# A change to a kernel

A Trainium2 kernel in raw Bass. Each change is traced through the code before it is run; then its result is given, and at the end why.

## The inputs

From the reference program:

~~~python
D_MODEL = 1024
BATCH = 1
SEQ = 512
DEPTH = 2
GRID_W = 64
CTX_LEN = 256
N_MIXERS = 4
ROPE_BASE = 10000.0
NORM_EPS = 1e-6
NEG_INF = -1e30
Q_BLOCK = 128
NA_HEADS = 16
NA_HEAD_DIM = D_MODEL // NA_HEADS
NA_WIN_ROWS = 8
NA_WIN_COLS = 16
RW_HEAD = 64
RW_HEADS = D_MODEL // RW_HEAD
RW_DECAY_LORA = 64
RW_ICLR_LORA = 64
RW_GATE_LORA = 128
RW_GN_EPS = 64e-5
MLA_HEADS = 16
MLA_Q_RANK = 384
MLA_KV_RANK = 256
MLA_NOPE = 64
MLA_ROPE = 32
MLA_V = 64
SWA_Q_HEADS = 16
SWA_KV_HEADS = 4
SWA_GROUP = SWA_Q_HEADS // SWA_KV_HEADS
SWA_HEAD_DIM = 64
SWA_WINDOW = 128
N_EXPERTS = 16
EC_CAPACITY = 2
D_FF_EXPERT = 1024
N_BRANCHES = 4
BRANCH_WIDTH = 256
HEAD_DIM = 64
N_HEADS = BRANCH_WIDTH // HEAD_DIM
N_IDX_HEADS = 4
IDX_DIM = 32
TOPK_MAX = 256
CONV_WIDTH = 3
CHUNK = 128
N_GROUPS = 4
GROUP_DIM = BRANCH_WIDTH // N_GROUPS
PLE_DIM = 256
ROPE_THETA = 10000.0
EPS = 1e-6
IDX_W_SCALE = (N_IDX_HEADS * IDX_DIM) ** -0.5
IN_COLS = sum(IN_SPLITS)
_first_inputs = second_inputs
def setup_inputs(seed=0):
    out = dict(first_inputs(seed))
    for name, value in second_inputs(seed + 1).items():
        if name != "x":
            out[name + "_2"] = value
    return out
def setup_inputs(seed=0):
    import zlib
    import numpy as np
    out = dict(_drawn_inputs(seed))
    spreads = {}
    factors = {'na_q_g': 5.042, 'na_k_g': 4.19, 'rw_w1': 2.711, 'rw_w2': 2.807, 'rw_ln_b': 7.849}
    for name, (base, spread) in spreads.items():
        noise = np.random.default_rng([zlib.crc32(name.encode()), seed]).standard_normal(out[name].shape)
        drawn = base * np.exp(spread * noise) if base else spread * noise
        out[name] = jnp.asarray(drawn.astype(out[name].dtype))
    for name, factor in factors.items():
        out[name] = (out[name] * factor).astype(out[name].dtype)
    return out
~~~

## The kernel

This version passes the check below. Parts that the changes do not touch are left out, as marked.

~~~python
import itertools
from contextlib import ExitStack
import concourse.bass as bass
import numpy as np
from concourse import mybir
from concourse.alu_op_type import AluOpType as ALU
F32 = mybir.dt.float32
I32 = mybir.dt.int32
F32R = mybir.dt.float32r
ACT = mybir.ActivationFunctionType
AX = mybir.AxisListType.X
MUL, ADD, SUB, MAX = ALU.mult, ALU.add, ALU.subtract, ALU.max
# ... lines 13 to 95 left out
        before, self.empty[b] = self.empty[b], emptied
# ... lines 97 to 240 left out
def pe_turns(P, e, key, sources, *emptied):
# ... lines 242 to 245 left out
    for j, s in enumerate(sources):
# ... lines 247 to 249 left out
def pe_dense(P, e, stage, ring, loads, groups, lhs, emptied, nk=8, widths=None):
    for n, i in enumerate(loads):
# ... lines 252 to 265 left out
def norm_act(P, e, stage, x, junk, ss, chunks):
    for i, c in enumerate(chunks):
# ... lines 268 to 360 left out
def na_norm(P, I, xs, ring, hT, W):
# ... lines 362 to 417 left out
    def act(e):
# ... lines 419 to 435 left out
        for k in range(4, 8):
            for s, (a, b) in enumerate(((0, 512), (512, 768))):
                act_modulate(P, e, hT[:, k, a:b], hT[:, k, a:b], 0, 0, k, s).then_inc(*P.act.inc())
        P.end('na_norm', P.act)
    def dve(e):
# ... lines 441 to 465 left out
        for k in range(4):
            for s, (a, b) in enumerate(((0, 512), (512, 768))):
# ... lines 468 to 483 left out
    def sp(e):
        xv = xs[0].rearrange("(c p) n -> p c n", p=128)
        for i, src in enumerate((xv[:, 0:2], xv[:, 2:4], xs[1].rearrange("(c p) n -> p c n", p=128))):
            e.dma_start(x[:, 2 * i:2 * i + 2, :], src).then_inc(*s_x[i].inc('na'))
        for m, i in enumerate(loads):
# ... lines 489 to 494 left out
def na_qkv(P, I, mod, first, rest, W, hT, hTr, qT, kT, v, cs):
# ... lines 496 to 544 left out
    def act(e):
# ... lines 546 to 554 left out
        for u, (n, g) in enumerate(units):
# ... lines 556 to 573 left out
    def dve(e):
# ... lines 575 to 585 left out
        for u, (n, g) in enumerate(units):
# ... lines 587 to 629 left out
def na_attend(P, I, ring, held, O, qT, kT, v, oT):
# ... lines 631 to 667 left out
    def pe(e):
# ... lines 669 to 697 left out
        def weigh(u, p, i):
# ... lines 699 to 703 left out
            for j, ch in enumerate(chunks[i]):
# ... lines 705 to 913 left out
def moe_route(P, I, l, xs, x, cap, name, before, order, stored, chunks, nch, H, late, xinT, affT, posn, pix, bcc, posr, wslot, idr):
# ... lines 915 to 945 left out
    def pe(e):
        fence(P, e, before)
        cut = lambda ch, k: x[:, ch, braid(k)]
# ... lines 949 to 958 left out
        for s, sp_ in enumerate(spans):
# ... lines 960 to 989 left out
        for gi, (s, ch, e0, ne, cp) in enumerate(groups):
# ... lines 991 to 1011 left out
    def act(e):
# ... lines 1013 to 1023 left out
        for s, sp_ in enumerate(spans):
# ... lines 1025 to 1031 left out
        for gi, (s, ch, e0, ne, cp) in enumerate(groups):
# ... lines 1033 to 1037 left out
    def dve(e):
# ... lines 1039 to 1079 left out
        for gi, (s, ch, e0, ne, cp) in enumerate(groups):
# ... lines 1081 to 1136 left out
def moe_plan(order, nch):
# ... lines 1138 to 1156 left out
    def keep(ex):
        plan.append(('keep', ex))
        yield
        for g, group in enumerate(GROUPS):
# ... lines 1161 to 1164 left out
    for what, ex in order:
# ... lines 1166 to 1182 left out
def moe_experts(P, I, l, mod, srcs, acc, name, chunks, nch, H, late, xinT, affT, posn, pix, bcc, posr, wslot, idr):
# ... lines 1184 to 1454 left out
    def sp(e):
        u = H.nr
        for what, *a in plan:
            for _ in range(2 if what == 'tokens' else 1 if what == 'latents' and not two else 0):
# ... lines 1459 to 1462 left out
                if u == H.nr + 1:
# ... lines 1464 to 1472 left out
                    for s, (src, ch) in enumerate(zip(srcs, chunks)):
# ... lines 1474 to 1535 left out
        cut = lambda c, k: x[:, c, k * 128:(k + 1) * 128]
# ... lines 1537 to 1602 left out
def rw_project(P, I, acc, ready, xl, ring, hT, pv, stay, th, la, S, vd, gd, kk):
# ... lines 1604 to 1622 left out
    def pe(e):
        fence(P, e, 'rw_norm')
        for n, w, spans, dst in feats:
            for hs in range(2):
                i = R[2 * n + hs]
                W = ring.tile(i)
                for kf in range(4):
                    for si, (a, b) in enumerate(spans):
# ... lines 1631 to 1642 left out
        def sums(kf):
            e.wait_ge(*s_pair.at('rw'))
            e.wait_ge(*P.act.at('kksq', kf))
            for si, (a, b) in enumerate(BOTH):
# ... lines 1647 to 1650 left out
        for n, i in enumerate(R[4:6]):
# ... lines 1652 to 1663 left out
        for n, w, dst, fn in loras:
            for si, (a, b) in enumerate(BOTH):
# ... lines 1666 to 1687 left out
    def act(e):
# ... lines 1689 to 1697 left out
        for n, w, spans, dst in feats:
            for fe in range(8):
                if m >= 2:
                    e.wait_ge(*s_ev[m % 2].at('ev', m - 2))
                for si, (a, b) in enumerate(spans):
# ... lines 1703 to 1732 left out
        for n, w, dst, fn in loras:
            if n == 4:
                still(5)
            for si, (a, b) in enumerate(BOTH):
# ... lines 1737 to 1746 left out
    def dve(e):
# ... lines 1748 to 1760 left out
        def keys():
# ... lines 1762 to 1764 left out
            for kfs in (range(4), range(4, 8)):
                for kf in kfs:
                    e.wait_ge(*P.pe.at('kkn', kf, 1))
                    for si, (a, b) in enumerate(BOTH):
# ... lines 1769 to 1811 left out
    def sp(e):
        for i, (w, nk) in enumerate((('rw_w_k', 8), ('rw_w_r', 8), ('rw_w_v', 8), ('rw_g2', 1))):
# ... lines 1814 to 1829 left out
def rw_features(P, I, mod, ring, S, F, Tm, Ad, th, la, pv, Lm, bon, kk):
# ... lines 1831 to 1879 left out
    def pe(e):
# ... lines 1881 to 1885 left out
        def A(n, kf, z):
            for si, (a, b) in enumerate(BOTH):
# ... lines 1888 to 1926 left out
    def act(e):
        fence(P, e, 'rw_project', *stored)
        def A(n, kf, z):
            if n >= 2:
                e.wait_ge(*P.dve.at('decay', n - 2))
            for j, dst in ((0, lw[:, n % 2, :]), (1, ia[:, n % 3, :])):
# ... lines 1933 to 1935 left out
                for si, (a, b) in enumerate(BOTH):
# ... lines 1937 to 2137 left out
                e.wait_ge(*P.pe.at('rw_y', c, half))
                e.tensor_reduce(m[:, 8 * half:8 * half + 8], hv(P.bank('rw_y', c, half)), AX, ADD).then_inc(*P.dve.inc())
            e.wait_ge(*P.dve.last())
            e.tensor_scalar(m, m, 1.0 / 64, None, MUL).then_inc(*P.dve.inc())
            e.wait_ge(*P.dve.last())
            for half in range(2):
                e.tensor_tensor(hv(y[:, 512 * half:512 * half + 512]), hv(P.bank('rw_y', c, half)),
                                m[:, 8 * half:8 * half + 8].unsqueeze(2).to_broadcast([128, 8, 64]), SUB).then_inc(*P.dve.inc())
            P.dve.name('ycentred', c)
        if what == 'var':
            e.wait_ge(*P.act.at('ysq', c))
            e.tensor_reduce(r, hv(self.y[:, 5, :]), AX, ADD).then_inc(*P.dve.inc('yss', c))
        if what == 'scale':
            e.wait_ge(*P.pool.at('yrs', c))
            e.wait_ge(*P.dve.at('ycentred', c))
            e.tensor_tensor(hv(y), hv(y), b16(r), MUL).then_inc(*P.dve.inc())
            e.wait_ge(*self.s_lg.at('readout'))
            for row, how in ((4, MUL), (5, ADD)):
                e.wait_ge(*P.dve.last())
                e.tensor_tensor(y, y, self.V[:, row, :], how).then_inc(*P.dve.inc('scaled', c) if row == 5 else P.dve.inc())
        if what == 'mix':
            e.wait_ge(*P.dve.at('scaled', c))
            e.wait_ge(*P.pool.at('bonus', c))
            e.tensor_tensor(y, y, self.V[:, c, :], ADD).then_inc(*P.dve.inc())
            e.wait_ge(*self.s_g.at('readout'))
            e.wait_ge(*P.dve.last())
            e.tensor_tensor(y, y, self.g[c], MUL).then_inc(*P.dve.inc('readout', c))
        if what == 'turn':
            e.wait_ge(*P.pe.at('rw_oT', c, 0))
            e.tensor_copy(self.V[:, c, 0:512], P.bank('rw_oT', c, 0)).then_inc(*P.dve.inc('rw_oT', c, 0))
    def pool(self, e, what, c):
        P = self.P
        if what == 'mean':
            e.wait_ge(*P.pe.at('recur', self.last(c)))
            e.tensor_tensor(self.hv(self.V[:, c, :]), self.hv(self.V[:, c, :]), self.b16(self.bon[:, c, :]), MUL).then_inc(*P.pool.inc('bonus', c))
        if what == 'var':
            r = self.st[:, c, 1, :]
            e.wait_ge(*P.dve.at('yss', c))
            pool_rstd(P, e, r, r, 64, 64e-5, 'yrs', c)
    def sp(self, e, what, c):
        P = self.P
        if what == 'turn':
            e.wait_ge(*P.pe.at('rw_oT', c, 1))
            e.wait_ge(*P.sig("rwxl_out").at('rw'))
            e.dma_start(self.y[:, c, :], self.xl[c * 128:c * 128 + 128, :]).then_inc(*self.s_x[c].inc('residual'))
    def rows(self, e):
        P, I = self.P, self.I
        e.wait_ge(*P.pe.at('recur', 7))
        e.dma_start(self.V[:, 4, :], bc(I['rw_ln_g'][0])).then_inc(*self.s_lg.inc())
        e.dma_start(self.V[:, 5, :], bc(I['rw_ln_b'][0])).then_inc(*self.s_lg.inc('readout'))
        e.wait_ge(*P.dve.at('row', 185))
        for z in range(2):
            e.wait_ge(*P.sig(f"td{z}_out").at('td', 5))
        for c in (1, 2, 3, 0):
            e.dma_start(self.g[c], self.gd[c * 128:c * 128 + 128, :]).then_inc(*self.s_g.inc())
        self.s_g.name('readout')
def rw_scan_order(const, load, load_t, gram, blocks, level, recur, solve, read, rows_in):
    rows = iter(range(187))
    reads = iter(READ)
    def some(k):
        for u in itertools.islice(rows, k):
            solve(u)
    some(31)
    const()
    load(0)
    load(1)
    gram(0)
    for what in 'xvy':
        recur(0, what)
    blocks(0)
    some(1)
    load_t(0)
    for i in range(4):
        level(0, i)
    load_t(1)
    for q in range(24):
        if q + 2 < 24:
            load(q + 2)
        if q + 1 < 24:
            blocks(q + 1)
# ... lines 2218 to 2224 stand in the diff
            some(k)
            if q >= 20:
                for r in itertools.islice(reads, 1):
                    read(*r)
        if q + 2 < 24:
            load_t(q + 2)
        if q in (4, 16):
            rows_in(q)
def rw_scan(P, I, ring, F, Tm, Ad, Td, vd, Lm, acc, V, sa, sT, R):
    d = ExitStack()
    y, dt_ = acc[:, 0:4], acc[:, 4].rearrange("p (a b n) -> p a b n", a=2, b=2)
    main = P.sb([128, 2, 512], name="main", ctx=d)
    emm = P.sb([128, 2, 8, 6], name="emm", ctx=d)
    St = P.sb([128, 2, 8, 64], name="St", ctx=d)
    fm_ = P.sb([128, 2, 4, 4, 128], name="fm", ctx=d)
    tm2 = P.sb([128, 2, 2, 512], name="tm", ctx=d)
    lent = [ring.load((P.pe, 'recur', 23)) for _ in range(3)]
    loads = [by_products(P, ring) for _ in range(2)]
    spare = [ring.whole(i).rearrange("p a b -> p (a b)") for i in lent]
    GG = [P.sb([128, 8, 512], name="GG", ctx=d)[:], ring.whole(lent[0])]
    fm = [fm_[:, 0], fm_[:, 1], spare[1][:, 0:2048].rearrange("p (a b c) -> p a b c", a=4, b=4)]
    tm_ = [tm2[:, 0], tm2[:, 1], spare[1][:, 2048:3072].rearrange("p (a b) -> p a b", a=2)]
    TZ = [P.sb([128, 2, 2, 512], name="TZ", ctx=d)[:], spare[2][:, 0:2048].rearrange("p (a b c) -> p a b c", a=2, b=2)]
    Q = P.sb([128, 2, 512], name="Q", ctx=d)
    XU = P.sb([128, 2, 512], name="XU", ctx=d)
    spr = P.sb([128, 31 * 31], name="spr", ctx=d)
    s_c, s_v = P.sig("rwconst_in"), P.sig("rwv_in")
    s_f, s_t, s_d = [P.sig(f"f{i}_out") for i in range(3)], [P.sig(f"t{i}_out") for i in range(3)], [P.sig(f"dg{i}_out") for i in range(2)]
    square = lambda i: acc[:, i, :].rearrange("p (a b) -> p a b", a=32)
    A_of, T_of = (lambda n: sa[:, n % 2] if n else square(5)), (lambda n: sT[:, n % 2] if n else square(3))
    stored = [(s, 'all') for s in s_f + s_t + s_d] + [(P.sig(f"gate1{w}_out"), 'gate', 1, w) for w in range(2)]
    s_item = [P.sig(f"item{i}_in") for i in range(3)]
    s_sa = [P.sig(f"sa{i}_in") for i in range(2)]
    s_td = [P.sig(f"td{z}_out") for z in range(2)]
    s_dt = [P.sig(f"dt{i}_in") for i in range(2)]
    items = [(n, z, hg) for n in range(6) for z in range(2) for hg in range(2)]
    chunk = lambda q: ORDER[items[q][1]][items[q][0]]
    lat = lambda q: chunk(q) < 4
    hd = lambda X, h: X[64 * (h % 2):64 * (h % 2) + 64, h // 2, :]
    sq = lambda i: slice(i * 128, i * 128 + 128)
    by_head = lambda X, n: X.rearrange("p (i g n) -> p i g n", i=4, g=2)
    heads_of = lambda X: X.rearrange("p g (i n) -> p i g n", i=4)
    def couples(z, n):
        return [(b + z * n, b + (1 - z) * n) for b in range(0, 128, 2 * n)]
    sh = lambda h: slice(h * 64, h * 64 + 64)
    def row(u):
        n, i = divmod(u, 31)
        return n, i + 1, (n - 1 if i == 0 and n else None)
    def skip(*a):
        pass
    def pe(e):
        def const():
            fence(P, e, 'rw_features', *stored)
        def gram(q):
            n, z, hg = items[q]
            w = 2 if lat(q) else 1
            e.wait_ge(*s_item[q % 3].at('item', q))
            for h0 in range(0, 8, 2):
                banks = []
                for h in (h0, h0 + 1):
                    b, free = P.banks.take(('gram', q, h), (P.dve, 'gram', q, h))
                    banks.append(b)
                    for f in free:
                        e.wait_ge(*f)
                for j in (2, 3):
                    for h, b in zip((h0, h0 + 1), banks):
                        r = slice(64 * (h % 2), 64 * (h % 2) + 64)
                        ins = e.matmul(P.psum[:, b, (j - 2) * 256:(j - 2) * 256 + w * 128].rearrange("p (a n) -> p a n", a=w),
                                       hd(fm[q % 3][:, j], h), fm[q % 3][r, 0:w, h // 2, :], j == 2, True)
                ins.then_inc(*P.pe.inc('gram', q, h0 + 1))
        def level(q, step):
            z, G, T, Z = items[q][1], GG[q % 2], TZ[q % 2][:, 0], TZ[q % 2][:, 1]
            n = 32 if step < 2 else 64
            what = ('q5', 'z5', 'q6', 'z6')[step]
            of = lambda X, p, h, c: X[p:p + n, h % 2, (h // 2) * 128 + c:(h // 2) * 128 + c + n]
            Qh = lambda p, h: Q[p:p + n, step // 2, h * n:h * n + n]
            b, free = P.banks.take((what, q), (P.act, what, q))
            if step == 0:
                e.wait_ge(*P.dve.at('gram', q, 7))
                e.wait_ge(*P.act.at('blocks', q))
            else:
                e.wait_ge(*P.act.at(('q5', 'z5', 'q6')[step - 1], q))
            for f in free:
                e.wait_ge(*f)
            for h in range(8):
                out = lambda p: P.psum[p:p + n, b, h * n:h * n + n]
                for lo, hi in couples(z, n):
                    if step % 2 == 0:
                        ins = e.matmul(out(hi), G[lo:lo + n, h, 256 + hi:256 + hi + n], of(T, lo, h, lo), True, True)
                    else:
# ... lines 2315 to 2520 left out
    def sp(e):
# ... lines 2522 to 2546 left out
        def load(q):
# ... lines 2548 to 2552 left out
            for j, nm in enumerate('arbk'):
                if nm != 'r' or lat(q):
                    e.dma_start(fm[q % 3][:, j], F[nm, z][f, t].rearrange("(k p) t -> p k t", p=128)).then_inc(*s_item[q % 3].inc())
            for j, nm in enumerate('bk'):
# ... lines 2557 to 2577 left out
def rw_readout(P, I, mod, outs, ring, acc, V, R, loads):
# ... lines 2579 to 2608 left out
        for what in steps:
# ... lines 2610 to 2616 left out
    def dve(e):
        fence(P, e, 'rw_scan')
        for what in steps[:4]:
            R.dve(e, what, 0)
        for m, (c, n) in enumerate(order):
# ... lines 2622 to 2633 left out
        for what in steps:
# ... lines 2635 to 2661 left out
def hybrid(P, I, x, cs, dst, ring, front, spare, ready):
    norms = []
    for l in range(2):
        k_ = lambda *a, l=l: (f'h{l}',) + a
        with ExitStack() as c:
            oT, oTr = two_views(P, [128, 8, 512], "oT", c)
            hT, hTr = two_views(P, [128, 8, 512], "hT", c)
            W = [Parts(P, ring, *k_('mix', t), w=w, pool=(2, 3) if t in (3, 4, 6) else ()) for t, (c0, w) in enumerate(MIX)]
# ... lines 2670 to 2846 left out
def h_mix(P, I, l, k_, W, cs, N, xh, xl, o, aV, qkT, iT, big, fc, tok, madd, out):
# ... lines 2848 to 3106 left out
    def pool(e):
# ... lines 3108 to 3118 left out
        for j, (far, fill) in enumerate(((3e38, FMIN), (0.0, NEG))):
# ... lines 3120 to 3161 left out
def h_attend(P, I, l, k_, ring, hT, oT, o, aV, qkT, big, fc, tok, madd):
# ... lines 3163 to 3199 left out
        for u, kind, bq, s, before, step in order:
# ... lines 3201 to 3237 left out
        for u, kind, bq, s, before, step in order:
# ... lines 3239 to 3279 left out
        for u, kind, bq, s, before, step in order:
# ... lines 3281 to 3324 left out
        for u, kind, bq, s, before, step in order:
# ... lines 3326 to 3332 left out
    def sp(e):
        for n, i in enumerate(loads):
# ... lines 3335 to 3799 left out
~~~

## The check

Each version is built for the chip and then run in the instruction-level simulator with its race detector on. The run must end, and the outputs must be finite and agree with the reference within bounds. A version can fail by a data race, a semaphore race, a deadlock, NaN or inf, wrong values, a read of memory that it has not written, or a refusal by the build. The simulator fills memory that was never written with NaN and refuses most reads of bytes that still belong to an earlier tile.

## Change 1, to the kernel above

~~~diff
--- before.py
+++ after.py
@@ -2218,7 +2218,7 @@
             gram(q + 1)
         for what in 'xvy' if q else '':
             recur(q, what)
-        for i, (what, k) in enumerate((('u', 3), ('s', 3), ('w', 3), ('end', 2))):
+        for i, (what, k) in enumerate((('u', 3), ('s', 3), ('w', 3), ('end', 2)) if q < 3 else (('u', 2), ('s', 2), ('w', 2), ('end', 2))):
             if q + 1 < 24:
                 level(q + 1, i)
             recur(q, what)
~~~

### Trace

1. The diff has one hunk, in `rw_scan_order`. For q ≥ 3 the `some(k)` counts go from 3,3,3,2 (11 rows per trip) to 2,2,2,2 (8 rows); q = 0, 1, 2 stay at 11. It changes when `solve(u)` is emitted relative to `load`, `gram`, `level`, `recur`, `load_t` and `rows_in`. The affected names are `('row', u)`, the `td{z}_out` stores and whatever waits on them. Shapes, slots and banks keep their sizes.

2. Are all 187 rows still emitted? `some(31)` and `some(1)` give 32 before the loop. Trips 0 to 2 add 33, making 65 (rows 0..64). The remaining 122 need 15.25 trips of 8: after q = 17 the count is 65 + 15·8 = 185 (rows 0..184), and the first `some(2)` of q = 18 issues rows 185 and 186. All are emitted, and later calls slice an empty iterator. In the old order the count after q = 13 was 186, and q = 14 issued row 186.

3. Does `load_t` still find its solved T? `row(u)` gives `n - 1` as the finished item when i is 0 and n is nonzero, so item n finishes at row 31(n+1): 62, 93, 124, 155, 186. Items have q = 4n + 2z + hg, and `load_t(q + 2)` stands at the end of trip q, so item n is first needed at the end of trip 4n − 2.
   n = 1, end of q = 2: rows through 64, 62 included.
   n = 2, end of q = 6: 97 issued, 93 included.
   n = 3, end of q = 10: 129 issued, 124 included.
   n = 4, end of q = 14: 161 issued, 155 included.
   n = 5, end of q = 18: all 187 issued, 186 included.
   Program order is kept for every `load_t`; the bodies of `load_t` and `solve` are left out.

4. Does any other call rely on the solve being over? `if q in (4, 16): rows_in(q)` is a fixed point. The printed `rows` waits `P.pe.at('recur', 7)`, then `P.dve.at('row', 185)`, then `P.sig(f"td{z}_out").at('td', 5)` for both z, before loading `self.g[c]`. It cannot run whole at q = 4, since recurrence 7 has not been fed by then: only loads through 6 are emitted. So its place is trip 16. The binding of `rows_in` is left out; the function's waits and the two call points are printed.

5. Trip 16 under both counts. Old: all 187 rows were issued by trip 14, so row 185 and the td 5 stores precede the call on every queue. New: after trip 16 the count is 65 + 14·8 = 177, rows 0..176. Row 185 lies in trip 18, two trips after the wait.

6. Can another queue reach row 185 while the caller stands still? Take the sync queue, which holds `load`. It has issued loads through 18 and then waits. Next in its order is `load(19)` at the head of trip 17. PE in trip 18 runs `gram(19)`, whose line is `e.wait_ge(*s_item[q % 3].at('item', q))` with q = 19, and that item is never loaded. Vector owns the gram evacuation, as `(P.dve, 'gram', q, h)` shows, so its gram 19 work stands before the `some(2)` of trip 18 and cannot be done. Row 185 is never executed. The cycle is: sync waits for row 185, Vector's gram 19 work before that row needs PE gram 19, PE waits for load 19, sync is stopped.

7. Would an issuing queue other than sync escape? On ScalarE, the caller would hold back its later `blocks` and level evacuations; `level` waits `P.act.at('blocks', q)`, so PE stops on trip 17's `level(18)`, and the recurrences with it. The td 5 wait adds a second tie, because item 5 ends only at row 186, also in trip 18. Each queue runs its own stream in order, so a wait is not passed by later instructions. The pool binding cannot be excluded from the printed lines, though `rows` sits beside the sync loads in style.

8. Are there possible races from later rows? `A_of` and `T_of` use n % 2 slots guarded by left-out waits; later solving only lengthens their use. The readout writes into V rows 4 and 5 wait on recurrence 7, which is unchanged. Nothing printed shows a missing order here.

9. Weighing: the T deadlines of step 3 hold, but the trip-16 wait for row 185 and td 5 now comes ahead of the work that produces them. With the loads behind it on the same queue, this stops on every schedule. The forecast is a deadlock.

Verdict before the run: it deadlocks (chance of passing: 6 in 100).

### Result

The version deadlocked.

~~~text
DeadlockException: Deadlock detected!
simulate(): machine quiescent with 17 timeline(s) still parked — deadlock:
  core 0 I-11232: parked on SemWait { wait: SyncWait { sync_type: semaphore, id: 179, ant_name: Some("item1_in"), wait_mode: sem_ge_imm, wait_value: Some(624), wait_reg: None }, receive_overhead_ns: 12 }
  core 0 I-21668: parked on SemWait { wait: SyncWait { sync_type: semaphore, id: 186, ant_name: Some("dt1_in"), wait_mode: sem_ge_imm, wait_value: Some(160), wait_reg: None }, receive_overhead_ns: 4 }
  core 0 I-26336: parked on SemWait { wait: SyncWait { sync_type: semaphore, id: 186, ant_name: Some("dt1_in"), wait_mode: sem_ge_imm, wait_value: Some(160), wait_reg: None }, receive_overhead_ns: 11 }
  core 0 I-29724: parked on SemWait { wait: SyncWait { sync_type: semaphore, id: 100, ant_name: Some("pe_done"), wait_mode: sem_ge_imm, wait_value: Some(1165), wait_reg: None }, receive_overhead_ns: 35 }
[cut]
~~~

## Trying a fix

Step 6 found it: `item1_in` at 624, likely item 19 (39 increments of 16), and `dt1_in` at 160, likely T load 19, both lie behind the trip-16 `rows_in`. `pe_done` 1165 stays unidentified; the message is cut. The call must follow rows 185 and 186, in trip 18.

~~~diff
--- before.py
+++ after.py
@@ -2229,6 +2229,6 @@
         if q + 2 < 24:
             load_t(q + 2)
-        if q in (4, 16):
-            rows_in(q)
+        if q in (4, 18):
+            rows_in(min(q, 16))
 def rw_scan(P, I, ring, F, Tm, Ad, Td, vd, Lm, acc, V, sa, sT, R):
     d = ExitStack()
~~~

At the end of trip 18 all 187 rows and `load_t(20)` are already issued, and rows 185 and 186 need no load beyond item 20, so the waits can be met. The reads start in trip 20, after the call. `min(q, 16)` keeps the arguments 4 and 16 that the left-out binding receives. The remaining risk is a left-out wait or slot guard that counts on the old row rate or the old place of the call. Chance of passing: 85 in 100.

The patched version passed the check.

The pass bears out the call's place and cures the fault: the waits stand as before, now after the rows that they need. The thinner row rate stays. Linking the two semaphores to item 19 and T load 19 guesses at left-out increments, and the pass does not prove it. The patched version was not run on a chip.

## Why change 1 failed

The deciding rule comes from the code: a wait in an in-order stream must not precede the work that its own producer needs. Before the change, 32 + 14·11 = 186 rows, row 185 included, were out by trip 13, and row 186, with the td 5 stores, in trip 14, which protected the call at trip 16. A chip would hang too: the Trainium skill, "Debugging Trainium Hangs", names unsatisfiable semaphore waits as a cause of hangs. Not run there.

The trace in hindsight. The forecast was right, and by the same cause. Step 5 decided it, and step 6 closed the cycle.

The recounts in steps 2 and 3 hold: 185 rows after trip 17, and 65, 97, 129, 161 and 187 at the `load_t` deadlines.

Steps 4 and 7 rested on the left-out binding of `rows_in`; the parked DMA waits support the sync queue without naming the caller. The patched version supports step 3, as its unchanged `load_t` places complete there.

To carry over. When a change thins out work that is interleaved with other calls by a fixed schedule, recount at which trip each awaited item is emitted, and compare it with every hard-coded call point whose queue also feeds that work.
